# Software-pipelining the interleaved prompt and stream attention rounds: PSUM bank for the head output, staging order, and cache-key prefetch across SP, PE, ACT and DVE

A Trainium2 kernel in raw Bass, reviewed for correctness before it was run.

## The reference

~~~python
import math
import jax, jax.numpy as jnp
from jax import lax
import numpy as np
D_MODEL = 1024
BATCH = 1
SEQ = 512
DEPTH = 2
DEC_BATCH = 8
DEC_SEQ = 16
PAST_LEN = 512
CHUNK = 64
Q_BLOCK = 128
N_A_LAYERS = max(1, DEPTH // 2)
N_B_LAYERS = DEPTH - N_A_LAYERS
HD_A = 64
H_A = D_MODEL // (2 * HD_A)
QA = H_A * 2 * HD_A
HD_B = 64
H_B = D_MODEL // HD_B
QB = H_B * HD_B
ROT_DIM = HD_A // 4
ROPE_THETA = 500000.0
D_FF = 2816
RMS_EPS = 1e-6
FORGET_BIAS_INIT = 2.0
kernel_name = 'yoco_diff_fox_macaron_stream_step'
def rms_norm(x, g):
    xf = x.astype(jnp.float32)
    y = xf * lax.rsqrt(jnp.mean(xf * xf, axis=-1, keepdims=True) + RMS_EPS)
    return (y * g.astype(jnp.float32)).astype(x.dtype)
def swiglu(x, w_gate, w_up, w_down):
    return (jax.nn.silu(x @ w_gate) * (x @ w_up)) @ w_down
def partial_rope(x, pos):
    half = ROT_DIM // 2
    inv_freq = jnp.power(ROPE_THETA, -jnp.arange(half, dtype=jnp.float32) * 2.0 / ROT_DIM)
    ang = pos[:, None] * inv_freq[None, :]
    shape = (pos.shape[0],) + (1,) * (x.ndim - 3) + (half,)
    cos = jnp.cos(ang).reshape(shape).astype(x.dtype)
    sin = jnp.sin(ang).reshape(shape).astype(x.dtype)
    x1 = x[..., :half]
    x2 = x[..., half:ROT_DIM]
    return jnp.concatenate([x1 * cos - x2 * sin, x2 * cos + x1 * sin, x[..., ROT_DIM:]], axis=-1)
def to_blocks(a):
    b, t = a.shape[:2]
    a = a.reshape((b, t // Q_BLOCK, Q_BLOCK) + a.shape[2:])
    return jnp.moveaxis(a, 1, 0)
def from_blocks(a):
    a = jnp.moveaxis(a, 0, 1)
    return a.reshape((a.shape[0], a.shape[1] * a.shape[2]) + a.shape[3:])
def diff_attn_prompt(q, k, v, lam):
    t = q.shape[1]
    scale = HD_A ** -0.5
    key_chunk = jnp.arange(t) // CHUNK
    def block(args):
        qb, bi = args
        qpos = bi * Q_BLOCK + jnp.arange(Q_BLOCK)
        mask = key_chunk[None, :] <= (qpos // CHUNK)[:, None]
        s = jnp.einsum('bqhcd,bkhcd->bhcqk', qb, k, preferred_element_type=jnp.float32) * scale
        p = jax.nn.softmax(jnp.where(mask, s, -jnp.inf), axis=-1)
        pd = p[:, :, 0] - lam * p[:, :, 1]
        return jnp.einsum('bhqk,bkhe->bqhe', pd.astype(v.dtype), v)
    out = lax.map(block, (to_blocks(q), jnp.arange(t // Q_BLOCK)))
    return from_blocks(out)
def diff_attn_sample(q, k_new, v_new, k_past, v_past, lam):
    p_len = k_past.shape[1]
    scale = HD_A ** -0.5
    s = jnp.concatenate([
        jnp.einsum('bqhcd,bkhcd->bhcqk', q, k_past, preferred_element_type=jnp.float32),
        jnp.einsum('bqhcd,bkhcd->bhcqk', q, k_new, preferred_element_type=jnp.float32)], axis=-1) * scale
    p = jax.nn.softmax(s, axis=-1)
    pd = (p[:, :, 0] - lam * p[:, :, 1]).astype(v_new.dtype)
    return (jnp.einsum('bhqk,bkhe->bqhe', pd[..., :p_len], v_past)
            + jnp.einsum('bhqk,bkhe->bqhe', pd[..., p_len:], v_new))
def fox_prompt(q, k, v, logf):
    t = q.shape[1]
    scale = HD_B ** -0.5
    f_cum = jnp.cumsum(logf, axis=1)
    f_key = jnp.transpose(f_cum, (0, 2, 1))
    kpos = jnp.arange(t)
    def block(args):
        qb, fq, bi = args
        qpos = bi * Q_BLOCK + jnp.arange(Q_BLOCK)
        s = jnp.einsum('bqhd,bkhd->bhqk', qb, k, preferred_element_type=jnp.float32) * scale
        s = s + jnp.transpose(fq, (0, 2, 1))[..., None] - f_key[:, :, None, :]
        s = jnp.where(kpos[None, :] <= qpos[:, None], s, -jnp.inf)
        p = jax.nn.softmax(s, axis=-1)
        return jnp.einsum('bhqk,bkhd->bqhd', p.astype(v.dtype), v)
    out = lax.map(block, (to_blocks(q), to_blocks(f_cum), jnp.arange(t // Q_BLOCK)))
    return from_blocks(out)
def fox_sample(q, k_new, v_new, logf_new, k_past, v_past, logf_past):
    p_len = k_past.shape[1]
    t = q.shape[1]
    scale = HD_B ** -0.5
    f_cum = jnp.cumsum(jnp.concatenate([logf_past.astype(jnp.float32), logf_new], axis=1), axis=1)
    f_bht = jnp.transpose(f_cum, (0, 2, 1))
    f_q = f_bht[:, :, p_len:]
    s_past = (jnp.einsum('bqhd,bkhd->bhqk', q, k_past, preferred_element_type=jnp.float32) * scale
              + f_q[..., None] - f_bht[:, :, None, :p_len])
    s_new = (jnp.einsum('bqhd,bkhd->bhqk', q, k_new, preferred_element_type=jnp.float32) * scale
             + f_q[..., None] - f_q[:, :, None, :])
    causal = jnp.tril(jnp.ones((t, t), dtype=bool))
    s_new = jnp.where(causal, s_new, -jnp.inf)
    p = jax.nn.softmax(jnp.concatenate([s_past, s_new], axis=-1), axis=-1).astype(v_new.dtype)
    return (jnp.einsum('bhqk,bkhd->bqhd', p[..., :p_len], v_past)
            + jnp.einsum('bhqk,bkhd->bqhd', p[..., p_len:], v_new))
def trunk(x, past, g_norm, w_ffn_gate, w_ffn_up, w_ffn_down, w_qkv_a, lambda_a, g_sub_a, w_o_a,
          g_kv_b, w_kv_b, w_f_b, b_f_b, w_q_b, w_o_b, g_final):
    b, t, _ = x.shape
    p0 = 0 if past is None else past[0].shape[2]
    pos = jnp.arange(t, dtype=jnp.float32) + p0
    a_k, a_v = [], []
    b_k = b_v = b_logf = None
    for l in range(DEPTH):
        if l == N_A_LAYERS:
            hkv = rms_norm(x, g_kv_b)
            kv = (hkv @ w_kv_b).reshape(b, t, 2, H_B, HD_B)
            b_k, b_v = kv[:, :, 0], kv[:, :, 1]
            b_logf = jax.nn.log_sigmoid((hkv @ w_f_b).astype(jnp.float32) + b_f_b.astype(jnp.float32))
        x = x + 0.5 * swiglu(rms_norm(x, g_norm[l, 0]), w_ffn_gate[l, 0], w_ffn_up[l, 0], w_ffn_down[l, 0])
        h = rms_norm(x, g_norm[l, 1])
        if l < N_A_LAYERS:
            qkv = h @ w_qkv_a[l]
            q = partial_rope(qkv[..., :QA].reshape(b, t, H_A, 2, HD_A), pos)
            k = partial_rope(qkv[..., QA:2 * QA].reshape(b, t, H_A, 2, HD_A), pos)
            v = qkv[..., 2 * QA:].reshape(b, t, H_A, 2 * HD_A)
            lam_init = 0.8 - 0.6 * math.exp(-0.3 * l)
            lq = lambda_a[l].astype(jnp.float32)
            lam = jnp.exp(jnp.sum(lq[0] * lq[1])) - jnp.exp(jnp.sum(lq[2] * lq[3])) + lam_init
            if past is None:
                o = diff_attn_prompt(q, k, v, lam)
            else:
                o = diff_attn_sample(q, k, v, past[0][l], past[1][l], lam)
            o = rms_norm(o, g_sub_a[l]) * (1.0 - lam_init)
            x = x + o.reshape(b, t, QA) @ w_o_a[l]
            a_k.append(k)
            a_v.append(v)
        else:
            j = l - N_A_LAYERS
            q = (h @ w_q_b[j]).reshape(b, t, H_B, HD_B)
            if past is None:
                o = fox_prompt(q, b_k, b_v, b_logf)
            else:
                o = fox_sample(q, b_k, b_v, b_logf, past[2], past[3], past[4])
            x = x + o.reshape(b, t, QB) @ w_o_b[j]
        x = x + 0.5 * swiglu(rms_norm(x, g_norm[l, 2]), w_ffn_gate[l, 1], w_ffn_up[l, 1], w_ffn_down[l, 1])
    y = rms_norm(x, g_final)
    return y, jnp.stack(a_k), jnp.stack(a_v), b_k, b_v, b_logf
def setup_inputs(seed: int = 0) -> dict:
    key = jax.random.key(seed)
    ks = jax.random.split(key, 22)
    D = D_MODEL
    def nrm(k, shape, scale):
        return scale * jax.random.normal(k, shape, dtype=jnp.float32)
    return {
        'x_prompt': nrm(ks[0], (BATCH, SEQ, D), 1.0),
        'x_sample': nrm(ks[1], (DEC_BATCH, DEC_SEQ, D), 1.0),
        'cache_a_k': nrm(ks[2], (N_A_LAYERS, DEC_BATCH, PAST_LEN, H_A, 2, HD_A), 1.0),
        'cache_a_v': nrm(ks[3], (N_A_LAYERS, DEC_BATCH, PAST_LEN, H_A, 2 * HD_A), 1.0),
        'cache_b_k': nrm(ks[4], (DEC_BATCH, PAST_LEN, H_B, HD_B), 1.0),
        'cache_b_v': nrm(ks[5], (DEC_BATCH, PAST_LEN, H_B, HD_B), 1.0),
        'cache_b_logf': jax.nn.log_sigmoid(FORGET_BIAS_INIT + nrm(ks[6], (DEC_BATCH, PAST_LEN, H_B), 1.0)),
        'g_norm': 1.0 + nrm(ks[7], (DEPTH, 3, D), 0.02),
        'w_ffn_gate': nrm(ks[8], (DEPTH, 2, D, D_FF), D ** -0.5),
        'w_ffn_up': nrm(ks[9], (DEPTH, 2, D, D_FF), D ** -0.5),
        'w_ffn_down': nrm(ks[10], (DEPTH, 2, D_FF, D), D_FF ** -0.5),
        'w_qkv_a': nrm(ks[11], (N_A_LAYERS, D, 3 * QA), D ** -0.5),
        'lambda_a': nrm(ks[12], (N_A_LAYERS, 4, HD_A), 0.1),
        'g_sub_a': 1.0 + nrm(ks[13], (N_A_LAYERS, 2 * HD_A), 0.02),
        'w_o_a': nrm(ks[14], (N_A_LAYERS, QA, D), QA ** -0.5),
        'g_kv_b': 1.0 + nrm(ks[15], (D,), 0.02),
        'w_kv_b': nrm(ks[16], (D, 2 * QB), D ** -0.5),
        'w_f_b': nrm(ks[17], (D, H_B), D ** -0.5),
        'b_f_b': FORGET_BIAS_INIT + nrm(ks[18], (H_B,), 0.1),
        'w_q_b': nrm(ks[19], (N_B_LAYERS, D, QB), D ** -0.5),
        'w_o_b': nrm(ks[20], (N_B_LAYERS, QB, D), QB ** -0.5),
        'g_final': 1.0 + nrm(ks[21], (D,), 0.02),
    }
def reference(x_prompt, x_sample, cache_a_k, cache_a_v, cache_b_k, cache_b_v, cache_b_logf,
              g_norm, w_ffn_gate, w_ffn_up, w_ffn_down, w_qkv_a, lambda_a, g_sub_a, w_o_a,
              g_kv_b, w_kv_b, w_f_b, b_f_b, w_q_b, w_o_b, g_final):
    y_prompt, new_a_k_prompt, new_a_v_prompt, new_b_k_prompt, new_b_v_prompt, new_b_logf_prompt = trunk(
        x_prompt, None, g_norm, w_ffn_gate, w_ffn_up, w_ffn_down, w_qkv_a, lambda_a, g_sub_a, w_o_a,
        g_kv_b, w_kv_b, w_f_b, b_f_b, w_q_b, w_o_b, g_final)
    y_sample, new_a_k_sample, new_a_v_sample, new_b_k_sample, new_b_v_sample, new_b_logf_sample = trunk(
        x_sample, (cache_a_k, cache_a_v, cache_b_k, cache_b_v, cache_b_logf),
        g_norm, w_ffn_gate, w_ffn_up, w_ffn_down, w_qkv_a, lambda_a, g_sub_a, w_o_a,
        g_kv_b, w_kv_b, w_f_b, b_f_b, w_q_b, w_o_b, g_final)
    return (y_prompt, y_sample,
            new_a_k_prompt, new_a_v_prompt, new_b_k_prompt, new_b_v_prompt, new_b_logf_prompt,
            new_a_k_sample, new_a_v_sample, new_b_k_sample, new_b_v_sample, new_b_logf_sample)
_drawn_inputs = setup_inputs
def setup_inputs(seed=0):
    import zlib
    import numpy as np
    out = dict(_drawn_inputs(seed))
    spreads = {}
    factors = {'g_sub_a': 4.038,
     'g_kv_b': 7.941,
     'g_final': 20.743,
     'cache_b_logf': 8.188,
     'b_f_b': 3.409}
    for name, (base, spread) in spreads.items():
        noise = np.random.default_rng([zlib.crc32(name.encode()), seed]).standard_normal(out[name].shape)
        drawn = base * np.exp(spread * noise) if base else spread * noise
        out[name] = __import__('jax').numpy.asarray(drawn.astype(out[name].dtype))
    for name, factor in factors.items():
        out[name] = (out[name] * factor).astype(out[name].dtype)
    return out
~~~

## The kernel before

This version passed the check below.

Parts that the change does not touch are left out, as marked.

~~~python
from contextlib import ExitStack, contextmanager
import concourse.bass as bass
from concourse import mybir
F32 = mybir.dt.float32
F32R = mybir.dt.float32r
ALU = mybir.AluOpType
ACT = mybir.ActivationFunctionType
AX = mybir.AxisListType.X
P = 128
D = 1024
KB = D // P
NP, DB, DS = 512, 8, 16
T = NP + DB * DS
TB = T // P
HT = T // 2
FF = 2816
GRP = 2
FB = FF // P // GRP
PAST = 512
PB = PAST // P
PAIR = 8
HB = 16
EPS = 1e-6
SCALE = 0.125
NEG = -1e30
LAM_INIT = 0.2
IDENT, CAUSAL, CHUNKED, SPREAD, SAME, OTHER, STEP, QSEL, QTRI = (i * P for i in range(9))
COMP0 = 9 * P
COMP1 = COMP0 + 1
ROPE = COMP0 + 2
NCONST = ROPE + TB * 16
FFN_TILES = GRP * (2 * FB + KB)
QKV_TILES, KV_TILES, SQ_TILES = 24, 16, 8
BASE = {}
_n = 0
for _name, _k in (("ffn0", FFN_TILES), ("qkv", QKV_TILES), ("oa", SQ_TILES), ("ffn1", FFN_TILES), ("kv", KV_TILES),
                  ("wf", 1), ("ffn2", FFN_TILES), ("qb", SQ_TILES), ("ob", SQ_TILES), ("ffn3", FFN_TILES)):
    BASE[_name] = _n
    _n += _k
def primed(n):
    return n + 1
class Count:
# ... lines 43 to 54 left out
def yoco_stream_step(nc, x_prompt, x_sample, cache_a_k, cache_a_v, cache_b_k, cache_b_v, cache_b_logf,
# ... lines 56 to 59 left out
    with ExitStack() as ctx:
        ctx.enter_context(nc.allow_non_contiguous_dma("gate biases and log-forget rows"))
        def sb(name, shape, dt=F32):
            return ctx.enter_context(nc.sbuf_tensor(name, shape, dt))
        def lent(*specs):
            with ExitStack() as s:
                return [s.enter_context(nc.sbuf_tensor(*spec)) for spec in specs]
        sems = {}
        def sem(name):
            if name not in sems:
                sems[name] = ctx.enter_context(nc.semaphore(name))
# ... lines 71 to 94 left out
        PS = ctx.enter_context(nc.psum_tensor("PS", [P, 8, 512], F32))
# ... lines 96 to 102 left out
        FS = R1[:, 12800:14080].rearrange("p (g m) -> p g m", g=2)
        PR = R2[:, 0:1024].rearrange("p (c k) -> p c k", c=2)
        pT = R2[:, 1024:5120].rearrange("p (c k q) -> p c k q", c=2, k=PB)
        FP = R2[:, 5120:6144].rearrange("p (c k) -> p c k", c=2)
# ... lines 107 to 116 left out
        LN = R1[:, 5120:5632].rearrange("p (k m) -> p k m", k=PB)
        LT = R1[:, 5632:6144]
# ... lines 119 to 123 left out
        EX = R1[:, 8704:8832]
        FC = R1[:, 8832:9360]
        LO = R1[:, 9408:10048]
# ... lines 127 to 131 left out
        def wide(bank, n=T):
            return PS[:, bank:bank + 2, :].rearrange("p b n -> p (b n)")[:, 0:n]
        def gcol(j, k=None):
            return gT[:, 8 * j:8 * j + 8] if k is None else gT[:, 8 * j + k:8 * j + k + 1]
        GSUB = gT[:, 64:65]
        neg_lam, comp = small[:, 0:1], small[:, 1:2]
        gsub = small[:, 2:3]
        G_KV, G_FINAL = 6, 7
# ... lines 140 to 145 left out
        def _(sp):
# ... lines 147 to 193 left out
            def load_attention(x, kc, vc, f_scr):
                def keys(b):
                    sp.dma_start(Knat, kc[b].rearrange("(k p) c -> p k c", p=P)).then_inc(sem("k_in" + x), 16)
                def values(b):
# ... lines 198 to 203 left out
                def rows(p):
                    if f_scr is not None:
                        for c in range(2):
                            sp.dma_start(FP[:, c, :], f_prompt_scr[bass.ds(p * 2 + c, 1), :].to_broadcast([P, NP])).then_inc(
                                sem("row_in"), 16)
                if x == "A":
                    sp.wait_ge(sem("ht_readyA"), 32)
                    keys(0)
                    sp.dma_start(own, new_mask).then_inc(sem("own_in"), 16)
                    sp.wait_ge(sem("ak_stored"), 32)
                else:
                    sp.wait_ge(sem("qT_copied"), 1)
                    keys(0)
                rows(0)
                forget(0)
                values(0)
                with sp.Fori(1, DB) as b:
                    sp.wait_ge(sem("kt_ready" + x), b * 8)
                    keys(b)
                    if f_scr is not None:
                        sp.wait_ge(sem("biased" + x), b * 2)
                        forget(b)
                        sp.wait_ge(sem("rows_free"), b)
                        rows(b)
                    sp.wait_ge(sem("pv_ready" + x), b * 2)
                    values(b)
                sp.wait_ge(sem("o_ready" + x), primed(PAIR))
            load_ffn(0, BASE["ffn0"])
            load_rows(w_qkv_a[0], BASE["qkv"], 6)
            load_attention("A", cache_a_k[0].rearrange("b t h c d -> b t (h c d)"),
                       cache_a_v[0].rearrange("b t h e -> b t (h e)"), None)
            load_square(w_o_a[0], BASE["oa"])
            load_ffn(1, BASE["ffn1"])
            load_rows(w_kv_b, BASE["kv"], 4)
            s = BASE["wf"] % 2
            tile(BASE["wf"], s, raw[s][:, 0:1024].rearrange("p (k m) -> p k m", k=KB)[:, :, 0:HB],
                 w_f_b.rearrange("(k p) h -> p k h", p=P))
            sp.wait_ge(w_used, BASE["kv"])
            for k in range(PB):
                sp.dma_start(LN[:, k, :].rearrange("p (b h) -> p b h", b=DB),
                             cache_b_logf[:, k * P:(k + 1) * P, :].rearrange("b p h -> p b h")).then_inc(sem("logf_in"), 16)
            load_ffn(2, BASE["ffn2"])
# ... lines 246 to 288 left out
        def _(pe):
            def flip(dst, src, rows=P):
                return pe.transpose(dst, src, cst[0:rows, IDENT:IDENT + rows])
            def stationary_tile(slot, kb, x_hi, x_lo, out, ready=None):
                for k in range(kb):
                    if ready is not None and ready(k) is not None:
# ... lines 295 to 308 left out
            def ffn(f, base, norm):
                for g in range(GRP):
                    at = base + g * (2 * FB + KB)
                    def hidden(i, first, count):
# ... lines 313 to 320 left out
                        if not isinstance(blk, int) or blk >= 1:
                            pe.wait_ge(sem("up_read"), primed(blk))
                        stationary_tile(1 - s, KB, xn_hi, xn_lo, pair(1))
                    count = (f * GRP + g) * FB
# ... lines 325 to 328 left out
                    ready = (f * GRP + g) * FB
                    pe.wait_ge(sem("act_ready"), primed(ready + FB - 2))
                    down(at, FB, act_hi, act_lo, lambda k: (sem("act_ready"), primed(ready + FB)) if k == FB - 2 else None)
            rounds = [0]
            def down(at, kb, hi, lo, ready=None):
                done = rounds[0] * KB
                rounds[0] += 1
# ... lines 336 to 340 left out
            def token_tile(at, done, n, norm):
                for u in range(4):
                    s = (at + u) % 2
                    pe.wait_ge(w_split, n * 4 + (at + u + 1))
                    for kk in range(2):
                        k = 2 * u + kk
                        pe.wait_ge(sem("xn_ready"), primed(norm * KB + k + 1))
                        for t in range(TB):
                            if k == 0:
# ... lines 350 to 361 left out
                            bank = n % 4
                            if n >= 4:
                                pe.wait_ge(sem(("ht_act" if n % 2 else "ht_dve") + x), (n - 4) // 2 + 1)
                            for j, t in enumerate(blocks):
                                last = flip(PS[:, bank, j * P:(j + 1) * P], src[:, w, t, h * P:(h + 1) * P])
                            last.then_inc(sem("ht_ready" + x), 1)
            def attend(x):
                mask = cst[:, CHUNKED:CHUNKED + P] if x == "A" else cst[:, CAUSAL:CAUSAL + P]
                parts = range(1 if x == "A" else 2)
                def scores(h, t):
                    if t == 0:
                        pe.wait_ge(sem("qk_staged" + x), h + 1)
                        pe.wait_ge(sem("o_read" + x), primed(h))
                    else:
                        pe.wait_ge(sem("pt_read" + x), h * 4 + t)
                    for c in range(2):
                        rows = slice(64 * c, 64 * c + 64)
                        pe.matmul(PS[:, c, 0:(t + 1) * P], qh[rows, t * P:(t + 1) * P], kh[rows, 0:(t + 1) * P],
                                  start=True, stop=False)
                        last = pe.matmul(PS[:, c, t * P:(t + 1) * P], ident, mask, start=False, stop=True)
                    last.then_inc(sem("s_ready" + x), 1)
                def turn(h, t):
                    pe.wait_ge(sem("p_ready" + x), h * 4 + t + 1)
                    for c in parts:
                        for k in range(t + 1):
                            last = flip(PS[:, c, k * P:(k + 1) * P], PR[:, c, k * P:(k + 1) * P])
                    last.then_inc(sem("pt_ready" + x), 1)
                def output(h):
                    pe.wait_ge(sem("pt_read" + x), h * 4 + 4)
                    pe.wait_ge(sem("v_staged" + x), h + 1)
                    for c in parts:
                        e = slice(0, P) if x == "A" else slice(64 * c, 64 * c + 64)
                        for k in range(PB):
                            last = pe.matmul(PS[e, 0, k * P:512], vh[:, k, e], pT[:, c, k, k * P:512],
                                             start=(k == 0), stop=(k == PB - 1), skip_group_check=True)
                    last.then_inc(sem("o_ready" + x), 1)
                def turn_keys(b, heads):
                    for h in heads:
                        if h == 0:
                            pe.wait_ge(sem("k_in" + x), b * 16 + 16)
                        if h >= 2:
                            pe.wait_ge(sem(("kt_dve" if h % 2 else "kt_act") + x), b * 4 + (h - 2) // 2 + 1)
                        for k in range(PB):
                            last = flip(PS[:, 6 + h % 2, k * P:(k + 1) * P], Knat[:, k, h * P:(h + 1) * P])
                        last.then_inc(sem("kt_ready" + x), 1)
                def stream_scores(b):
                    pe.wait_ge(sem("kt_dve" + x), b * 4 + 4)
                    pe.wait_ge(sem("kt_act" + x), b * 4 + 4)
                    pe.wait_ge(sem("q_staged" + x), b + 1)
                    pe.wait_ge(sem("oT_read" + x), primed(b * 2))
                    for g in range(2):
                        new = PS[:, 3 + 2 * g, 0:P]
                        for j in range(4):
                            h, rows = 4 * g + j, slice(32 * j, 32 * j + 32)
                            pe.matmul(PS[rows, 2 + 2 * g, :], qbd[:, h, :], kTc[:, h, :], start=True, stop=True,
                                      tile_position=(0, 32 * j), skip_group_check=True)
                            pe.matmul(new[rows], qbd[:, h, :], kT[:, h, NP:T], start=True, stop=False,
                                      tile_position=(0, 32 * j), skip_group_check=True)
                        if x == "A":
                            last = pe.matmul(new, ones_e[0:1, :], own[0:1, bass.ds(b * P, P)], start=False, stop=True,
# ... lines 422 to 426 left out
                def stream_turn(b, g):
                    pe.wait_ge(sem("norm_ready" + x), b * 2 + g + 1)
                    for k in range(PB + 1):
                        last = pe.matmul(wide(2 + 2 * g)[:, k * P:(k + 1) * P], (t0, t1)[g][:, k * P:(k + 1) * P],
                                         Cm[:, g, :], start=True, stop=True)
                    last.then_inc(sem("pd_ready" + x), 1)
                def stream_values(b, g):
                    if g == 0:
                        pe.wait_ge(sem("v_in" + x), b * 16 + 16)
                    pe.wait_ge(sem("pd_read" + x + str(g)), b + 1)
                    for k in range(PB + 1):
                        v = Vc[:, k, g * 512:(g + 1) * 512] if k < PB else vN[:, TB - 1, g * 512:(g + 1) * 512]
                        last = pe.matmul(PS[:, 2 + 2 * g, :], (t2, sqacc)[g][:, k * P:(k + 1) * P], v,
                                         start=(k == 0), stop=(k == PB))
                    last.then_inc(sem("pv_ready" + x), 1)
                def stream_output(b, g):
                    pe.wait_ge(sem("oN_ready" + x + str(g)), b + 1)
                    flip(PS[:, 3 + 2 * g, 0:P], oN[:, g, :]).then_inc(sem("oT_ready" + x), 1)
                def round_(i, following):
                    scores(i, 0)
                    stream_scores(i)
                    turn(i, 0)
                    if following:
                        turn_keys(i + 1, range(0, 2))
                    scores(i, 1)
                    if following:
                        turn_keys(i + 1, range(2, 8))
                    turn(i, 1)
                    stream_turn(i, 0)
                    stream_turn(i, 1)
                    scores(i, 2)
                    stream_values(i, 0)
                    turn(i, 2)
                    stream_output(i, 0)
                    scores(i, 3)
                    stream_values(i, 1)
                    turn(i, 3)
                    stream_output(i, 1)
                    output(i)
                turn_keys(0, range(8))
                with pe.Fori(0, PAIR - 1) as i:
                    round_(i, True)
                round_(PAIR - 1, False)
                pe.wait_ge(sem("o_read" + x), primed(PAIR))
            pe.sem_inc(sem("o_readyA"), 1)
            pe.sem_inc(sem("o_readyB"), 1)
            pe.wait_ge(setup_in, 16 * 9)
            flip(PS[:, 7, 0:65], gN[0:65, :], 65).then_inc(sem("g_turned"), 1)
            for k in range(KB):
                for g, blocks in enumerate((range(0, 4), range(4, 5))):
                    n = 2 * k + g
                    if n >= 4:
                        pe.wait_ge(sem("x_evac"), n - 3)
# ... lines 480 to 522 left out
            pe.wait_ge(sem("EX_done"), 1)
            pe.matmul(PS[:, 3, 0:DS], EX, cst[:, STEP:STEP + DS], start=True, stop=True).then_inc(sem("new_ready"), 1)
            pe.wait_ge(sem("new_read"), 1)
            ffn(2, BASE["ffn2"], 4)
# ... lines 527 to 544 left out
        def _(act):
# ... lines 546 to 559 left out
            def ffn(f, base):
                for g in range(GRP):
                    at, blk = base + g * (2 * FB + KB), (f * GRP + g) * FB
                    with act.Fori(0, FB) as i:
                        act.wait_ge(w_used, at + i * 2 + 1)
                        act.wait_ge(sem("up_read"), primed(blk + i))
                        act.activation(halves(t0[:, :]), pair(0), ACT.Silu).then_inc(sem("gate_read"), 1)
            def heads(x, parts):
                for w in range(parts):
                    dst = (qT, kT)[w] if parts == 2 else kT
                    for h in range(PAIR):
                        act.wait_ge(sem("ht_ready" + x), (w * PAIR + h) * 2 + 2)
                        act.activation(dst[:, h, NP:T], PS[:, (2 * h + 1) % 4, 0:P], ACT.Copy).then_inc(sem("ht_act" + x), 1)
            def attend(x):
                parts = range(1 if x == "A" else 2)
                def stage_queries(h):
                    act.activation(qh, qT[:, h, 0:NP], ACT.Copy)
                    act.activation(kh, kT[:, h, 0:NP], ACT.Copy).then_inc(sem("qk_staged" + x), 1)
                def stage_values(h, at):
                    act.activation(vh, vN[:, 0:PB, at], ACT.Copy).then_inc(sem("v_staged" + x), 1)
                def exps(h, t):
                    n = (t + 1) * P
                    act.wait_ge(sem("nb_ready" + x), h * 4 + t + 1)
                    for c in range(2):
                        src = PS[:, c, 0:n] if x == "A" else PR[:, c, 0:n]
                        last = act.activation(PR[:, c, 0:n], src, ACT.Exp, bias=st[:, 0, 2 + c:3 + c],
                                              scale=SCALE if x == "A" else 1.0, accum_out=st[:, 0, 4 + c:5 + c])
                    last.then_inc(sem("exp_done" + x), 1)
                def turned(h, t):
                    act.wait_ge(sem("pt_ready" + x), h * 4 + t + 1)
                    for c in parts:
                        last = act.activation(pT[:, c, 0:t + 1, t * P:(t + 1) * P],
                                              PS[:, c, 0:(t + 1) * P].rearrange("p (k q) -> p k q", q=P), ACT.Copy)
                    last.then_inc(sem("pt_read" + x), 1)
                def stage(b):
                    at = bass.ds(b * DS + NP, DS)
                    act.activation(qbd[0:64, :, 0:DS], qT[0:64, :, at], ACT.Copy)
                    act.activation(qbd[64:P, :, DS:2 * DS], qT[64:P, :, at], ACT.Copy).then_inc(sem("q_staged" + x), 1)
                def keys(b, heads):
                    for h in heads:
                        act.wait_ge(sem("kt_ready" + x), b * 8 + h + 1)
                        act.activation(kTc[:, h, :], PS[:, 6 + h % 2, :], ACT.Copy).then_inc(sem("kt_act" + x), 1)
                def stream_exps(b):
                    for g in range(2):
                        act.wait_ge(sem("snb_ready" + x), b * 2 + g + 1)
                        p = (t0, t1)[g][:, :]
                        act.activation(p, wide(2 + 2 * g) if x == "A" else p, ACT.Exp, bias=st[:, 1 + g, 2:3],
                                       scale=SCALE if x == "A" else 1.0,
                                       accum_out=st[:, 1 + g, 4:5]).then_inc(sem("sexp_done" + x), 1)
                def round_(i, following):
                    exps(i, 0)
                    stream_exps(i)
                    turned(i, 0)
                    if following:
                        stage(i + 1)
                        keys(i + 1, (0,))
                    exps(i, 1)
                    if following:
                        keys(i + 1, (2, 4, 6))
                    turned(i, 1)
                    act.wait_ge(sem("pd_ready" + x), i * 2 + 1)
                    act.activation(t2[:, :], wide(2), ACT.Copy).then_inc(sem("pd_read" + x + "0"), 1)
                    exps(i, 2)
                    turned(i, 2)
                    act.wait_ge(sem("pv_ready" + x), i * 2 + 1)
                    for j in range(4):
                        rows = slice(32 * j, 32 * j + 32)
                        last = act.activation(oN[rows, 0, :], PS[rows, 2, j * P:(j + 1) * P], ACT.Copy)
                    last.then_inc(sem("oN_ready" + x + "0"), 1)
                    exps(i, 3)
                    turned(i, 3)
                    if following:
                        stage_queries(i + 1)
                        act.wait_ge(sem("o_ready" + x), primed(i + 1))
                        stage_values(i + 1, bass.ds((i + 1) * P, P))
                stage_queries(0)
                stage_values(0, slice(0, P))
                act.wait_ge(sem("qbd_clear" + x), 1)
                stage(0)
                keys(0, (0, 2, 4, 6))
                with act.Fori(0, PAIR - 1) as i:
                    round_(i, True)
                round_(PAIR - 1, False)
            act.wait_ge(sem("lam_sums"), 1)
            act.activation(small[:, 4:6], small[:, 6:8], ACT.Exp).then_inc(sem("lam_exps"), 1)
            eps = small[:, 10:11]
            norm(0, 0)
            ffn(0, BASE["ffn0"])
            norm(1, 1)
# ... lines 649 to 658 left out
            with act.Fori(0, PAIR // 2) as i, count.loop(i, PAIR // 2, 2):
# ... lines 660 to 667 left out
                for u in range(2):
                    act.wait_ge(sem("o_scaled"), i * 2 + u + 3)
                    act.activation(xn_hi[:, i * 2 + u, :], oT[:, i * 2 + u, :], ACT.Copy).then_inc(sem("oA_hi"), 1)
            norm(2, 2)
            ffn(1, BASE["ffn1"])
# ... lines 673 to 695 left out
            with act.Fori(0, PAIR) as h:
                act.wait_ge(sem("oT_readB"), primed(2 * DB))
                act.wait_ge(sem("o_readB"), primed(PAIR))
                act.activation(xn_hi[:, h, :], oT[:, h, :], ACT.Copy).then_inc(sem("oB_hi"), 1)
            norm(5, 6)
            ffn(3, BASE["ffn3"])
# ... lines 702 to 708 left out
        def _(dve):
            step = sem("dve_step")
            count = Count()
            def norm(stat, n, g):
                if stat is not None:
                    dve.wait_ge(sem("root_ready"), stat + 1)
                with dve.Fori(0, KB // 2) as i:
                    dve.wait_ge(sem("xn_ready"), primed(i * 2 + n * KB))
                    for u in range(2):
                        k = i * 2 + u
                        dve.scalar_tensor_tensor(out=(t0, t2)[u][:, :], in0=xT[:, k, :], scalar=gT[:, bass.ds(k + 8 * g, 1)],
                                                 in1=t1[:, :], op0=ALU.mult, op1=ALU.mult).then_inc(sem("scaled"), 1)
                    for u in range(2):
                        k = i * 2 + u
                        dve.wait_ge(sem("hi_ready"), n * KB + k + 1)
                        dve.tensor_tensor(xn_lo[:, k, :], (t0, t2)[u][:, :], xn_hi[:, k, :].bitcast(F32),
                                          ALU.subtract).then_inc(sem("xn_ready"), 1)
                dve.wait_ge(sem("xn_ready"), primed((n + 1) * KB))
            def add_square(x):
                dve.tensor_tensor(t2[:, :], x, x, ALU.mult).then_inc(step, 1)
# ... lines 729 to 750 left out
            def ffn(f, base):
                for g in range(GRP):
                    at, blk = base + g * (2 * FB + KB), (f * GRP + g) * FB
                    with dve.Fori(0, FB) as i, count.loop(i, FB, 1):
                        dve.wait_ge(w_used, at + i * 2 + 2)
                        dve.wait_ge(sem("gate_read"), blk + i + 1)
                        dve.wait_ge(sem("act_ready"), primed(blk + i))
                        dve.tensor_tensor(halves(t1[:, :]), halves(t0[:, :]), pair(1), ALU.mult).then_inc(sem("up_read"), 1)
                        dve.wait_ge(sem("up_read"), primed(blk + i + 1))
                        dve.tensor_copy(act_hi[:, i, :], t1[:, :]).then_inc(step, 1)
                        dve.wait_ge(step, count.next())
# ... lines 762 to 764 left out
            def rows_out(dst, at, n0, tiles):
                with dve.Fori(0, tiles) as n:
                    dve.wait_ge(w_used, n * 4 + (at + 4 * n0 + 4))
                    for t in range(TB):
                        dve.tensor_copy(dst[:, t, bass.ds(n * 512, 512)], PS[:, t, :]).then_inc(sem("rows_read"), 1)
            def rope(x):
                v = x.rearrange("p t (m d) -> p t m d", d=64)
# ... lines 772 to 782 left out
            def heads(x, parts):
                for w in range(parts):
                    dst = (qT, kT)[w] if parts == 2 else kT
                    for h in range(PAIR):
                        dve.wait_ge(sem("ht_ready" + x), (w * PAIR + h) * 2 + 1)
                        dve.tensor_copy(dst[:, h, 0:NP], PS[:, (2 * h) % 4, :]).then_inc(sem("ht_dve" + x), 1)
            def attend(x):
                s0 = st[:, 0, :]
                def peak(h, t):
# ... lines 792 to 803 left out
                    dve.wait_ge(step, count.next())
                    dve.tensor_scalar(s0[:, 2:4], s0[:, 0:2], -SCALE if x == "A" else -1.0, None, ALU.mult).then_inc(
                        sem("nb_ready" + x), 1)
                def combine(h, t):
                    n = (t + 1) * P
                    p0, p1 = PR[:, 0, 0:n], PR[:, 1, 0:n]
# ... lines 810 to 812 left out
                    if x == "A":
                        dve.tensor_tensor(s0[:, 5:6], s0[:, 5:6], neg_lam, ALU.mult).then_inc(step, 1)
                        dve.tensor_scalar(p0, p0, s0[:, 4:5], None, ALU.mult).then_inc(step, 1)
                        count.next()
                        dve.wait_ge(step, count.next())
                        dve.scalar_tensor_tensor(out=p0, in0=p1, scalar=s0[:, 5:6], in1=p0, op0=ALU.mult,
                                                 op1=ALU.add).then_inc(sem("p_readyA"), 1)
                    else:
                        dve.tensor_scalar(p0, p0, s0[:, 4:5], None, ALU.mult)
                        dve.tensor_scalar(p1, p1, s0[:, 5:6], None, ALU.mult).then_inc(sem("p_readyB"), 1)
                def keys(b, heads):
                    for h in heads:
                        dve.wait_ge(sem("kt_ready" + x), b * 8 + h + 1)
                        dve.tensor_copy(kTc[:, h, :], PS[:, 6 + h % 2, :]).then_inc(sem("kt_dve" + x), 1)
                def stream_peaks(b):
                    for g in range(2):
# ... lines 829 to 833 left out
                        else:
# ... lines 835 to 839 left out
                            dve.wait_ge(sem("biasedB"), b * 2 + g + 1)
                        dve.tensor_scalar(s[:, 2:3], s[:, 0:1], -SCALE if x == "A" else -1.0, None, ALU.mult).then_inc(
                            sem("snb_ready" + x), 1)
                def stream_norms(b):
                    for g in range(2):
                        s = st[:, 1 + g, :]
# ... lines 846 to 851 left out
                        else:
                            dve.tensor_scalar(Cm[:, g, :], ident, s[:, 5:6], None, ALU.mult).then_inc(sem("norm_readyB"), 1)
                def stream_output(b, g):
                    dve.wait_ge(sem("oT_ready" + x), b * 2 + g + 1)
                    src = PS[:, 3 + 2 * g, 0:P].rearrange("p (j c q) -> p j c q", j=4, c=2)
                    at = bass.ds(b * DS + NP, DS)
                    if x == "A":
                        last = dve.tensor_copy(oT[:, 4 * g:4 * g + 4, at], src[:, :, 0, :])
                    else:
                        for c in range(2):
                            e = slice(64 * c, 64 * c + 64)
                            last = dve.tensor_copy(oT[e, 4 * g:4 * g + 4, at], src[e, :, c, :])
                    last.then_inc(sem("oT_read" + x), 1)
                def round_(i, following):
                    if x == "B":
                        dve.wait_ge(sem("row_in"), i * 32 + 32)
                    peak(i, 0)
                    stream_peaks(i)
                    combine(i, 0)
                    stream_norms(i)
                    if following:
                        keys(i + 1, (1,))
                    peak(i, 1)
                    if following:
                        keys(i + 1, (3, 5))
                    combine(i, 1)
                    if following:
                        keys(i + 1, (7,))
                    dve.wait_ge(sem("pd_ready" + x), i * 2 + 2)
                    dve.tensor_copy(sqacc[:, :], wide(4)).then_inc(sem("pd_read" + x + "1"), 1)
                    peak(i, 2)
                    combine(i, 2)
                    stream_output(i, 0)
                    peak(i, 3)
                    if x == "B":
                        dve.sem_inc(sem("rows_free"), 1)
                    combine(i, 3)
                    dve.wait_ge(sem("pv_ready" + x), i * 2 + 2)
                    for j in range(4):
                        rows = slice(32 * j, 32 * j + 32)
                        last = dve.tensor_copy(oN[rows, 1, :], PS[rows, 4, j * P:(j + 1) * P])
                    last.then_inc(sem("oN_ready" + x + "1"), 1)
                    stream_output(i, 1)
                    dve.wait_ge(sem("o_ready" + x), primed(i + 1))
                    dve.tensor_copy(oT[:, i, 0:NP], PS[:, 0, :]).then_inc(sem("o_read" + x), 1)
                if x == "A":
                    dve.wait_ge(sem("ak_stored"), 32)
                dve.memset(qbd, 0.0).then_inc(sem("qbd_clear" + x), 1)
                keys(0, (1, 3, 5, 7))
                per = 4 * (4 if x == "A" else 2) + (4 if x == "A" else 2)
                with dve.Fori(0, PAIR - 1) as i, count.loop(i, PAIR - 1, per):
                    round_(i, True)
                round_(PAIR - 1, False)
            dve.memset(ones_d[:, :], 1.0 / D).then_inc(sem("ones_made"), 1)
            dve.memset(ones_e[:, :], 1.0 / P).then_inc(sem("ones_made"), 1)
            dve.memset(small[:, 10:11], EPS).then_inc(sem("ones_made"), 1)
            for name in ("o_readA", "o_readB", "oT_readA", "oT_readB", "up_read", "xn_ready", "act_ready"):
                dve.sem_inc(sem(name), 1)
            dve.sem_inc(sem("down_read"), 2)
            dve.sem_inc(sem("o_scaled"), 2)
            dve.sem_inc(sem("rows_read"), TB)
            dve.wait_ge(setup_in, 16 * 9)
# ... lines 914 to 918 left out
            for k in range(KB):
                for g in range(2):
                    n = 2 * k + g
                    dve.wait_ge(sem("x_turned"), n + 1)
                    cols = slice(0, NP) if g == 0 else slice(NP, T)
                    dve.tensor_copy(xT[:, k, cols], PS[:, n % 4, 0:NP if g == 0 else P]).then_inc(sem("x_evac"), 1)
                dve.wait_ge(sem("x_evac"), 2 * k + 2)
                add_square(xT[:, k, :])
# ... lines 927 to 929 left out
            dve.wait_ge(step, count.next())
            dve.tensor_scalar(gsub, GSUB, 1.0 - LAM_INIT, None, ALU.mult).then_inc(step, 1)
            count.next()
            dve.wait_ge(sem("lam_exps"), 1)
            dve.tensor_tensor(small[:, 8:9], small[:, 5:6], small[:, 4:5], ALU.subtract).then_inc(step, 1)
            dve.wait_ge(step, count.next())
            dve.tensor_scalar(neg_lam, small[:, 8:9], -LAM_INIT, None, ALU.add).then_inc(step, 1)
            dve.wait_ge(step, count.next())
            dve.scalar_tensor_tensor(out=comp, in0=cst[:, COMP1:COMP1 + 1], scalar=neg_lam, in1=cst[:, COMP0:COMP0 + 1],
# ... lines 939 to 952 left out
            attend("A")
            dve.wait_ge(sem("o_readA"), primed(PAIR))
            dve.wait_ge(sem("oT_readA"), primed(2 * DB))
            def square_outputs(i):
                for u in range(2):
                    o = oT[:, i * 2 + u, :]
                    dve.tensor_tensor((sqacc, t2)[u][:, :], o, o, ALU.mult).then_inc(sem("o_squared"), 1)
            def scale_outputs(i, following):
                for u in range(2):
                    h = i * 2 + u
# ... lines 963 to 967 left out
                for u in range(2):
                    h = i * 2 + u
                    dve.wait_ge(sem("oA_hi"), h + 1)
                    dve.tensor_tensor(xn_lo[:, h, :], oT[:, h, :], xn_hi[:, h, :].bitcast(F32), ALU.subtract).then_inc(
                        sem("oA_split"), 1)
            square_outputs(0)
# ... lines 974 to 984 left out
            zt = lfT
            dve.tensor_scalar(halves(zt), pair(3)[0:HB], small[0:HB, 3:4], None, ALU.add).then_inc(step, 1)
            dve.wait_ge(step, count.next())
            dve.scalar_tensor_tensor(out=lf1, in0=zt, scalar=-1.0, in1=zt, op0=ALU.mult, op1=ALU.max).then_inc(
# ... lines 989 to 999 left out
            dve.wait_ge(step, count.next())
            dve.tensor_tensor_scan(FCp, ones16, lfT[:, 0:NP], 0.0, ALU.mult, ALU.add).then_inc(step, 1)
            dve.memset(sqacc[:, 0:NP], 1.0).then_inc(step, 1)
            count.next()
            dve.wait_ge(step, count.next())
            dve.tensor_scalar(FCp, FCp, -1.0 / SCALE, None, ALU.mult).then_inc(step, 1)
            dve.tensor_tensor_scan(FC[:, 0:PAST], sqacc[:, 0:PAST], LT, 0.0, ALU.mult, ALU.add).then_inc(step, 1)
            count.next()
# ... lines 1008 to 1012 left out
            new = lfN[:, TB - 1:TB, :].to_broadcast([P, DB, HB])
            dve.tensor_tensor(EX.rearrange("p (b h) -> p b h", b=DB), same, new, ALU.mult).then_inc(sem("EX_done"), 1)
            dve.wait_ge(sem("new_ready"), 1)
            dve.tensor_copy(small[:, 16:32], PS[:, 3, 0:DS]).then_inc(sem("new_read"), 1)
# ... lines 1017 to 1022 left out
            mine = FC[:, PAST:PAST + DS].rearrange("p (o t) -> p o t", o=1).to_broadcast([P, DB, DS])
            dve.tensor_tensor(EX.rearrange("p (b h) -> p b h", b=DB), same, mine, ALU.mult).then_inc(step, 1)
            dve.wait_ge(step, count.next())
            dve.scalar_tensor_tensor(out=LO[:, PAST:T], in0=EX, scalar=-1.0 / SCALE, in1=cst[:, OTHER:OTHER + P],
# ... lines 1027 to 1040 left out
            with dve.Fori(0, PAIR) as h:
                dve.wait_ge(sem("oB_hi"), h + 1)
                dve.tensor_tensor(xn_lo[:, h, :], oT[:, h, :], xn_hi[:, h, :].bitcast(F32), ALU.subtract).then_inc(
                    sem("oB_split"), 1)
            add_down(BASE["ob"], 1.0, True)
# ... lines 1046 to 1058 left out
_INS = ['x_prompt', 'x_sample', 'cache_a_k', 'cache_a_v', 'cache_b_k', 'cache_b_v', 'cache_b_logf', 'g_norm', 'w_ffn_gate',
        'w_ffn_up', 'w_ffn_down', 'w_qkv_a', 'lambda_a', 'g_sub_a', 'w_o_a', 'g_kv_b', 'w_kv_b', 'w_f_b', 'b_f_b', 'w_q_b',
        'w_o_b', 'g_final']
_OUTS = [(1, NP, D), (DB, DS, D), (1, 1, NP, 8, 2, 64), (1, 1, NP, 8, 128), (1, NP, HB, 64), (1, NP, HB, 64), (1, NP, HB),
# ... lines 1063 to 1086 left out
def kernel(**inputs):
# ... lines 1088 to 1094 left out
    for name in [*_INS, *consts]:
        a = _np.ascontiguousarray(inputs[name] if name in inputs else consts[name])
        arrays[f"in_{name}_dram"] = a
        args.append(nc.dram_tensor(f"in_{name}_dram", a.shape, _mybir.dt.from_np(a.dtype), kind="ExternalInput").ap())
    for i, shape in enumerate(_OUTS):
        args.append(nc.dram_tensor(f"out_{i}_dram", shape, F32, kind="ExternalOutput").ap())
    args.append(nc.dram_tensor("f_prompt_scr", (HB, NP), F32, kind="Internal").ap())
    args.append(nc.dram_tensor("f_sample_scr", (P, T), F32, kind="Internal").ap())
# ... lines 1103 to 1106 left out
~~~

## The change

The change shortens the critical path at the boundary between attention rounds. The prompt head's output moves from PSUM bank 0 to bank 6, so the next head's first score block can be computed and its peak taken before the current output is evacuated. Query, key and value staging on ACT, and the stream peaks and norms on DVE, are reordered to fill the waits. SP requests the next batch's cache keys one iteration ahead, through a peeled `following` body.

~~~diff
--- before.py
+++ after.py
@@ -216,18 +216,25 @@
                     keys(0)
                 rows(0)
                 forget(0)
                 values(0)
-                with sp.Fori(1, DB) as b:
-                    sp.wait_ge(sem("kt_ready" + x), b * 8)
-                    keys(b)
+                def following(b, more):
                     if f_scr is not None:
                         sp.wait_ge(sem("biased" + x), b * 2)
                         forget(b)
+                    if more:
+                        sp.wait_ge(sem("kt_ready" + x), b * 8 + 8)
+                        keys(b + 1)
+                    if f_scr is not None:
                         sp.wait_ge(sem("rows_free"), b)
                         rows(b)
                     sp.wait_ge(sem("pv_ready" + x), b * 2)
                     values(b)
+                sp.wait_ge(sem("kt_ready" + x), 8)
+                keys(1)
+                with sp.Fori(1, DB - 1) as b:
+                    following(b, True)
+                following(DB - 1, False)
                 sp.wait_ge(sem("o_ready" + x), primed(PAIR))
             load_ffn(0, BASE["ffn0"])
             load_rows(w_qkv_a[0], BASE["qkv"], 6)
             load_attention("A", cache_a_k[0].rearrange("b t h c d -> b t (h c d)"),
@@ -370,9 +377,10 @@
                 parts = range(1 if x == "A" else 2)
                 def scores(h, t):
                     if t == 0:
                         pe.wait_ge(sem("qk_staged" + x), h + 1)
-                        pe.wait_ge(sem("o_read" + x), primed(h))
+                        if not isinstance(h, int) or h > 0:
+                            pe.wait_ge(sem("pt_read" + x), h * 4)
                     else:
                         pe.wait_ge(sem("pt_read" + x), h * 4 + t)
                     for c in range(2):
                         rows = slice(64 * c, 64 * c + 64)
@@ -385,21 +393,25 @@
                     for c in parts:
                         for k in range(t + 1):
                             last = flip(PS[:, c, k * P:(k + 1) * P], PR[:, c, k * P:(k + 1) * P])
                     last.then_inc(sem("pt_ready" + x), 1)
-                def output(h):
+                def output(h, following):
+                    if following:
+                        pe.wait_ge(sem("kt_act" + x), h * 4 + 8)
                     pe.wait_ge(sem("pt_read" + x), h * 4 + 4)
                     pe.wait_ge(sem("v_staged" + x), h + 1)
                     for c in parts:
                         e = slice(0, P) if x == "A" else slice(64 * c, 64 * c + 64)
                         for k in range(PB):
-                            last = pe.matmul(PS[e, 0, k * P:512], vh[:, k, e], pT[:, c, k, k * P:512],
+                            last = pe.matmul(PS[e, 6, k * P:512], vh[:, k, e], pT[:, c, k, k * P:512],
                                              start=(k == 0), stop=(k == PB - 1), skip_group_check=True)
                     last.then_inc(sem("o_ready" + x), 1)
                 def turn_keys(b, heads):
                     for h in heads:
                         if h == 0:
                             pe.wait_ge(sem("k_in" + x), b * 16 + 16)
+                            if not isinstance(b, int) or b > 0:
+                                pe.wait_ge(sem("o_read" + x), primed(b - 1))
                         if h >= 2:
                             pe.wait_ge(sem(("kt_dve" if h % 2 else "kt_act") + x), b * 4 + (h - 2) // 2 + 1)
                         for k in range(PB):
                             last = flip(PS[:, 6 + h % 2, k * P:(k + 1) * P], Knat[:, k, h * P:(h + 1) * P])
@@ -442,9 +454,8 @@
                 def stream_output(b, g):
                     pe.wait_ge(sem("oN_ready" + x + str(g)), b + 1)
                     flip(PS[:, 3 + 2 * g, 0:P], oN[:, g, :]).then_inc(sem("oT_ready" + x), 1)
                 def round_(i, following):
-                    scores(i, 0)
                     stream_scores(i)
                     turn(i, 0)
                     if following:
                         turn_keys(i + 1, range(0, 2))
@@ -456,15 +467,18 @@
                     stream_turn(i, 1)
                     scores(i, 2)
                     stream_values(i, 0)
                     turn(i, 2)
+                    scores(i, 3)
                     stream_output(i, 0)
-                    scores(i, 3)
                     stream_values(i, 1)
                     turn(i, 3)
                     stream_output(i, 1)
-                    output(i)
+                    if following:
+                        scores(i + 1, 0)
+                    output(i, following)
                 turn_keys(0, range(8))
+                scores(0, 0)
                 with pe.Fori(0, PAIR - 1) as i:
                     round_(i, True)
                 round_(PAIR - 1, False)
                 pe.wait_ge(sem("o_read" + x), primed(PAIR))
@@ -575,8 +589,9 @@
                 def stage_queries(h):
                     act.activation(qh, qT[:, h, 0:NP], ACT.Copy)
                     act.activation(kh, kT[:, h, 0:NP], ACT.Copy).then_inc(sem("qk_staged" + x), 1)
                 def stage_values(h, at):
+                    act.wait_ge(sem("o_ready" + x), primed(h))
                     act.activation(vh, vN[:, 0:PB, at], ACT.Copy).then_inc(sem("v_staged" + x), 1)
                 def exps(h, t):
                     n = (t + 1) * P
                     act.wait_ge(sem("nb_ready" + x), h * 4 + t + 1)
@@ -607,10 +622,11 @@
                                        scale=SCALE if x == "A" else 1.0,
                                        accum_out=st[:, 1 + g, 4:5]).then_inc(sem("sexp_done" + x), 1)
                 def round_(i, following):
                     exps(i, 0)
+                    turned(i, 0)
+                    stage_values(i, bass.ds(i * P, P) if following else slice(i * P, (i + 1) * P))
                     stream_exps(i)
-                    turned(i, 0)
                     if following:
                         stage(i + 1)
                         keys(i + 1, (0,))
                     exps(i, 1)
@@ -626,15 +642,12 @@
                         rows = slice(32 * j, 32 * j + 32)
                         last = act.activation(oN[rows, 0, :], PS[rows, 2, j * P:(j + 1) * P], ACT.Copy)
                     last.then_inc(sem("oN_ready" + x + "0"), 1)
                     exps(i, 3)
-                    turned(i, 3)
                     if following:
                         stage_queries(i + 1)
-                        act.wait_ge(sem("o_ready" + x), primed(i + 1))
-                        stage_values(i + 1, bass.ds((i + 1) * P, P))
+                    turned(i, 3)
                 stage_queries(0)
-                stage_values(0, slice(0, P))
                 act.wait_ge(sem("qbd_clear" + x), 1)
                 stage(0)
                 keys(0, (0, 2, 4, 6))
                 with act.Fori(0, PAIR - 1) as i:
@@ -861,18 +874,19 @@
                         for c in range(2):
                             e = slice(64 * c, 64 * c + 64)
                             last = dve.tensor_copy(oT[e, 4 * g:4 * g + 4, at], src[e, :, c, :])
                     last.then_inc(sem("oT_read" + x), 1)
-                def round_(i, following):
+                def first_peak(i):
                     if x == "B":
                         dve.wait_ge(sem("row_in"), i * 32 + 32)
                     peak(i, 0)
+                def round_(i, following):
+                    combine(i, 0)
                     stream_peaks(i)
-                    combine(i, 0)
-                    stream_norms(i)
                     if following:
                         keys(i + 1, (1,))
                     peak(i, 1)
+                    stream_norms(i)
                     if following:
                         keys(i + 1, (3, 5))
                     combine(i, 1)
                     if following:
@@ -891,14 +905,17 @@
                         rows = slice(32 * j, 32 * j + 32)
                         last = dve.tensor_copy(oN[rows, 1, :], PS[rows, 4, j * P:(j + 1) * P])
                     last.then_inc(sem("oN_ready" + x + "1"), 1)
                     stream_output(i, 1)
+                    if following:
+                        first_peak(i + 1)
                     dve.wait_ge(sem("o_ready" + x), primed(i + 1))
-                    dve.tensor_copy(oT[:, i, 0:NP], PS[:, 0, :]).then_inc(sem("o_read" + x), 1)
+                    dve.tensor_copy(oT[:, i, 0:NP], PS[:, 6, :]).then_inc(sem("o_read" + x), 1)
                 if x == "A":
                     dve.wait_ge(sem("ak_stored"), 32)
                 dve.memset(qbd, 0.0).then_inc(sem("qbd_clear" + x), 1)
                 keys(0, (1, 3, 5, 7))
+                first_peak(0)
                 per = 4 * (4 if x == "A" else 2) + (4 if x == "A" else 2)
                 with dve.Fori(0, PAIR - 1) as i, count.loop(i, PAIR - 1, per):
                     round_(i, True)
                 round_(PAIR - 1, False)
~~~

## The check

The check is the build for the chip, then a run in the instruction-level simulator with its race detector on. The run must end, and the outputs must be finite and agree with the reference within bounds. The ways it can end:

A. it passes
B. a data race: two accesses to the same memory (SBUF, PSUM or DRAM) that nothing orders, a PSUM bank conflict among them
C. a semaphore race: a wait that different increments can meet, or an increment or clear that is not ordered with a wait and can change what the wait sees
D. deadlock or hang: instructions wait on each other for ever, whether the build finds the cycle, the simulator stops, or the run times out
E. NaN or inf turns up in an output or on the way
F. wrong values: finite, but they differ from the reference by more than the check allows
G. a read of memory that was never written or still holds another tile's data, or an access out of bounds
H. the build refuses the kernel: no space, an operand or instruction that the hardware rules do not allow, or a check of the builder such as low-precision accumulation
I. the chip stops the program with an error

## The review, before the run

**Bank 6 (new home of the head output).** Three parties use it.
- PE writes even-head key transposes, read by ACT `keys`. `output(i, True)` waits `kt_act >= 4i+8`. ACT does 4 increments for batch 0 and 4 per round, so 4(i+2) means every even head of batch i+1 has been read.
- DVE reads the output with `dve.tensor_copy(oT[:, i, 0:NP], PS[:, 6, :])`. The next PE write in a following round is `turn_keys(i+1)` head 0. It waits `o_read >= primed(i)`, which is the prime plus outputs 0..i-1.
- The last round has no `turn_keys`, so `output(7)` has no direct `o_read` wait. It needs `pt_read >= 32`, which traces through `p_ready` to DVE `combine(7, ·)`. That follows the copy of output 6 in DVE order, so it is safe.

**Banks 0 and 1.** `scores(i+1, 0)` drops the `o_read` wait and takes `pt_read >= 4(i+1)`, meaning ACT `turned(i,3)` has read the transposes. The score reads of (i,3) by DVE and ACT precede that through `exp_done` and `p_ready`. `scores(0,0)` keeps its earlier place after `turn_keys(0, range(8))`, and its removed wait was already satisfied by the prime.

**pT (least trusted place).** `turned(i,0)` now writes `pT` before ACT's explicit `o_ready` wait, and `output(i-1)` reads `pT`. `turned(i,0)` waits `pt_ready >= 4i+1`. That increment comes from `turn(i,0)`, which PE issues after `output(i-1)`. In-order PE completion closes this; the code already relies on it wherever only `last` carries the increment.

**vh.** `stage_values(i)` waits `o_ready >= primed(i) = i+1`, so output i-1 is done. `output(i)` waits `v_staged >= i+1`. Round 0 is met by the prime.

**qh, kh.** `stage_queries(i+1)` follows `exps(i,3)`. Its `nb_ready` wait implies DVE saw `s_ready` for `scores(i,3)`, the last reader.

**PR and st.** In B, `peak(i+1,0)` rewrites PR after `s_ready >= 4(i+1)+1`, which PE posts after `turn(i,3)` has read PR. In A, `exps(i+1,0)` inherits the same order through `nb_ready`. `combine(i,3)` has finished with the `st[:,0]` columns before `first_peak(i+1)`. Stream statistics sit in `st[:,1+g]`, so moving `stream_norms` past `peak(i,1)` does not mix them.

**kTc and qbd.** ACT and DVE write them only after `stream_exps` and `stream_peaks` of round i, which depend on `stream_scores(i)` having finished.

**SP.** `keys(1)` waits 8. The loop b=1..6 loads keys 2..7 after `kt_ready >= 8b+8`. The peeled b=7 loads no key. `forget`, `rows` and `values` still run for 1..7 with their old gates. One key load is in flight on `k_in` at a time. `rows(i+1)` needs `rows_free >= i+1`, so `row_in` cannot be met by the wrong load.

**Deadlock walk.** At a round's end, PE does `stream_output(i,1)`, `scores(i+1,0)`, `output(i)`. DVE does `stream_output(i,1)`, `first_peak(i+1)`, then waits `o_ready`. The B row load needs `biasedB`, `kt_ready 8(i+1)+8` and `rows_free`, all met earlier in round i. `turned(i,3)` waits on nothing from round i+1. `stage_values(i)` waits on `output(i-1)`, whose `v_staged` came from round i-1. Key heads 2..7 alternate ACT and DVE evacuations, and each `kt_act` or `kt_dve` wait is met by an earlier queued copy. No cycle is found.

**Step counting.** One `peak(0,0)` moves before the loop, and each trip gains one at its end. The trip still holds four peaks, four combines and the stream steps, so `per` stays right. Trips 0..6 produce peaks up to 7, and the final round adds no first peak.

**Build and numerics.** Index expressions such as `b + 1` stay within 8. `primed(b - 1)` is plain register arithmetic. The output still fills all 512 columns, and its first matmul starts the group, so the bank change alters no value.

A 87%, B 5%, C 1%, D 3%, E 0.5%, F 1.5%, G 0.5%, H 1%, I 0.5%.

Forecast: A

## The result

The version passed the check.

## Which parts matter

Each of these was run through the same check:

- the change without its part at lines 220 to 230 (from `with sp.Fori(1, DB) as b:`) of the kernel before: passed the check
- the change without its part at lines 875 to 901 (from `if following:`) of the kernel before: was refused by the build ("AssertionError: (17, 20) /   line 721, in yoco_stream_step: @block.vector /   line 966, in _: attend("A")")

## Why

The pass rests on each engine's code order plus the semaphore chains. The two runs with a part left out test only the SP prefetch and the step count.

**Bank 6, from key transposes to head output.**
- `output(i, True)` waits `pe.wait_ge(sem("kt_act" + x), h * 4 + 8)`. ACT counts 4 for batch 0 and 4 per following round, so the wait asks for every even head of batch i+1. At i=6 it asks for 32, which is the full total of 8 batches of 4.
- ACT runs `keys(i + 1, (2, 4, 6))` before `turned(i, 3)`. The `pt_read` wait in `output` therefore already implies this order.

**Bank 6, from head output to the next keys.**
- `turn_keys(i+1)` waits `pe.wait_ge(sem("o_read" + x), primed(b - 1))`. With b = i+1 that is i+1: the prime plus outputs 0..i-1.
- Slip (not run): with `primed(b)`, PE would stand in `turn_keys(i+1)` waiting for the read of output i. `output(i, following)` comes later in the same PE round, so PE would wait on itself.
- `output(7)` has no direct `o_read` wait. It is ordered by `pt_read` 32, then `turned(7,3)`, `turn(7,3)` and `combine(7,3)`, which follows the copy of output 6 on DVE.

**Banks 0 and 1.**
- `scores(i+1, 0)` waits `pt_read` 4(i+1), the last transposes read in round i.
- Slip (not run): placed before `turn(i, 3)`, it would stop PE ahead of the transposes that ACT's `turned(i, 3)` needs.

**vh and pT.**
- `stage_values(i)` waits `primed(h)`, that is i+1, so output i-1 has finished reading `vh`. Slip (not run): `primed(h + 1)` would hold ACT for `output(i)`, while `output(i)` waits for the `v_staged` that ACT posts after that wait.
- `turned(i, 0)` now overwrites `pT` before ACT's explicit `o_ready` wait for output i-1. Its `pt_ready` increment comes from `turn(i, 0)`, which PE issues after `output(i-1)`. The Trainium skill's PSUM page states that matmuls start and complete in program order.

**DVE order and step count.**
- `first_peak(0)` precedes the loop and each following trip calls `first_peak(i + 1)` near its end, just before the wait and copy for output i. A trip keeps four peaks, four combines and the stream steps.
- For A, `per` is 4*4 + 4 = 20. Leaving out lines 875 to 901 removes every `first_peak` call and the re-inserted `stream_norms(i)`, and the build stops with `AssertionError: (17, 20)`. The missing 3 match one peak and the two stream norms; the exact split lies in lines left out above.
- That part also holds the change of copy source from bank 0 to bank 6. The build stopped first, so a stale bank 0 copy was not run.

**SP prefetch.** The version without this part passed, so passing the check does not need it. The key thresholds are unchanged: `keys(1)` after 8 and `keys(b + 1)` after 8b+8. The new B order puts `rows(b)` behind `kt_ready` 8b+8. That is met inside round b-1, before `first_peak(b)` needs the rows.

**Not settled.** No run removes the new `kt_act` or `o_read` wait alone. The `pt_read` chain above suggests that the `kt_act` wait is redundant. The `o_read` wait looks redundant too: `turn(i, 0)`, ahead of it on PE, waits for DVE's `combine(i, 0)`, which follows the copy of output i-1. Neither was run. Nothing shown measures speed.

## On a chip

A simulator pass does not show that bank 6 stays free of collisions under real timing; the Trainium skill's PSUM page says two engines on one bank and quadrant at once raise an error rather than stall. The `pT` and `output(7)` chains also rest on in-order completion, which that page states for matmuls, while for ACT and DVE it states strict FIFO queues. No chip run is shown.

## The review in hindsight

The forecast of A was right. The step that decided it was pairing each reused buffer with its last reader through numbers: `kt_act` 4i+8 and `o_read` `primed(i)` for bank 6, `pt_read` 4(i+1) for banks 0 and 1, and the `turn(i,0)` after `output(i-1)` chain for `pT`.

It also followed the last round separately, where `output(7)` has no direct `o_read` wait, instead of assuming the loop's guard covers it.

Its claim that `per` stays right was borne out. Leaving out the part that holds the `first_peak` calls and the moved `stream_norms` gave 17 against 20.

One small omission: it presented the `kt_act` and `o_read` waits as what protects bank 6, without noting that ACT and DVE order already appear to give the same protection. That did not affect the forecast.

## What to carry to other kernels

When a result moves to another PSUM bank, find the bank's previous reader and its next writer, and check both handovers, including the peeled last round, where the new waits may be absent (here both are). When work moves across a loop boundary, recount the steps per trip and check that the prologue and the last trip balance; here a count assertion in the build caught an unbalanced version. That assertion guards counts only: which bank is read and what orders the accesses must still be traced by hand.
